# A change to a kernel

A Trainium2 kernel in Tile. Each change is traced through the code before it is run; then its result is given, and at the end why.

## The inputs

From the reference program:

~~~python
D_MODEL = 1024
BATCH = 1
SEQ = 1024
DEPTH = 1
EPS = 1e-6
N_BRANCH = 3
BRANCH_WIDTH = D_MODEL // 2
GLA_HEADS = 4
GLA_DV = BRANCH_WIDTH // GLA_HEADS
GLA_DK = GLA_DV // 2
GLA_RANK = 16
GLA_TAU = 16.0
GLA_CHUNK = 16
GLA_QK = GLA_HEADS * GLA_DK
GLA_V = GLA_HEADS * GLA_DV
SC_WIDTH = BRANCH_WIDTH
CONV_K = 3
DIL_PATTERNS = ((128, 1), (512, 4), (2048, 16))
DIL_GROUPS = len(DIL_PATTERNS)
DIL_HEADS = 4
DIL_HD = BRANCH_WIDTH // DIL_HEADS
DIL_W = DIL_GROUPS * DIL_HEADS * DIL_HD
DIL_BLOCK = 128
ROPE_THETA = 10000.0
D_FF = 2816
IN_SIZES = (GLA_QK, GLA_QK, GLA_V, GLA_V, GLA_RANK,
            SC_WIDTH, SC_WIDTH, SC_WIDTH,
            DIL_W, DIL_W, DIL_W)
IN_COLS = sum(IN_SIZES)
kernel_name = "hybrid_gated_gla_shortconv_dilated_attn"
_drawn_inputs = setup_inputs
def setup_inputs(seed: int = 0) -> dict:
    key = jax.random.key(seed)
    ks = jax.random.split(key, 24)
    f32 = jnp.float32
    def nrm(k, shape, scale):
        return jax.random.normal(k, shape, f32) * scale
    def gain(k, shape):
        return 1.0 + 0.02 * jax.random.normal(k, shape, f32)
    x = jax.random.normal(ks[0], (BATCH, SEQ, D_MODEL), f32)
    offset = jax.random.randint(ks[1], (BATCH, 1), 0, 4096, dtype=jnp.int32)
    positions = (offset + jnp.arange(SEQ, dtype=jnp.int32)[None, :]).astype(jnp.int32)
    return {
        "x": x,
        "positions": positions,
        "w_in": nrm(ks[2], (DEPTH, D_MODEL, IN_COLS), D_MODEL ** -0.5),
        "w_alpha_up": nrm(ks[3], (DEPTH, GLA_RANK, GLA_QK), GLA_RANK ** -0.5),
        "b_alpha": nrm(ks[4], (DEPTH, GLA_QK), 0.1),
        "gla_norm_g": gain(ks[5], (DEPTH, GLA_DV)),
        "sc_conv_w": nrm(ks[6], (DEPTH, CONV_K, SC_WIDTH), CONV_K ** -0.5),
        "w_gate": nrm(ks[7], (DEPTH, D_MODEL, N_BRANCH * D_MODEL), D_MODEL ** -0.5),
        "b_gate": nrm(ks[8], (DEPTH, N_BRANCH * D_MODEL), 0.02),
        "w_branch": nrm(ks[9], (DEPTH, N_BRANCH, BRANCH_WIDTH, D_MODEL), BRANCH_WIDTH ** -0.5),
        "w_mix_out": nrm(ks[10], (DEPTH, D_MODEL, D_MODEL), D_MODEL ** -0.5),
        "pre_mix_g": gain(ks[11], (DEPTH, D_MODEL)),
        "post_mix_g": gain(ks[12], (DEPTH, D_MODEL)),
        "pre_ffn_g": gain(ks[13], (DEPTH, D_MODEL)),
        "post_ffn_g": gain(ks[14], (DEPTH, D_MODEL)),
        "w_ff_gate": nrm(ks[15], (DEPTH, D_MODEL, D_FF), D_MODEL ** -0.5),
        "w_ff_up": nrm(ks[16], (DEPTH, D_MODEL, D_FF), D_MODEL ** -0.5),
        "ff_conv_w": nrm(ks[17], (DEPTH, CONV_K, D_FF), CONV_K ** -0.5),
        "ff_conv_b": nrm(ks[18], (DEPTH, D_FF), 0.02),
        "w_ff_down": nrm(ks[19], (DEPTH, D_FF, D_MODEL), D_FF ** -0.5),
    }
def setup_inputs(seed=0):
    import zlib
    import numpy as np
    out = dict(_drawn_inputs(seed))
    spreads = {}
    factors = {'b_alpha': 3.052,
     'gla_norm_g': 5.73,
     'b_gate': 8.0,
     'post_mix_g': 3.507,
     'pre_ffn_g': 3.299,
     'post_ffn_g': 4.964,
     'ff_conv_b': 4.892}
    for name, (base, spread) in spreads.items():
        noise = np.random.default_rng([zlib.crc32(name.encode()), seed]).standard_normal(out[name].shape)
        drawn = base * np.exp(spread * noise) if base else spread * noise
        out[name] = __import__('jax').numpy.asarray(drawn.astype(out[name].dtype))
    for name, factor in factors.items():
        out[name] = (out[name] * factor).astype(out[name].dtype)
    return out
~~~

## The kernel

This version passes the check below. Parts that the changes do not touch are left out, as marked.

~~~python
import math
from contextlib import ExitStack, nullcontext
import numpy as np
import concourse.bass as bass
from concourse import mybir
from concourse._compat import with_exitstack
F32 = mybir.dt.float32
F32R = mybir.dt.float32r
I32 = mybir.dt.int32
U8 = mybir.dt.uint8
AF = mybir.ActivationFunctionType
OP = mybir.AluOpType
T = 1024
D = 1024
FF = 2816
EPS = 1e-6
HD = 128
SCALE = HD ** -0.5
THETA = 10000.0
IN_COLS = 7696
COL_GQ, COL_GK, COL_GV, COL_GO, COL_A = 0, 256, 512, 1024, 1536
COL_SB, COL_SC, COL_SX = 1552, 2064, 2576
COL_DQ, COL_DK, COL_DV = 3088, 4624, 6160
NEG = -1.0e30
K_ID, K_MA, K_M2, K_INV = 0, 128, 384, 512
K_ALL = 513
M_ID, M_LV = 0, 128
M_ALL = 128 + 7 * 64
C_BG, C_SW, C_FW, C_FB, C_BA = 0, 24, 36, 102, 124
C_ALL = 126
# ... lines 31 to 48 left out
def two_pi_parts():
    parts, rest = [], 2.0 * math.pi
    for _ in range(5):
        e = math.floor(math.log2(rest))
        q = 2.0 ** (e - 5)
        v = math.floor(rest / q) * q
        parts.append(v)
        rest -= v
    parts.append(rest)
    return parts
@with_exitstack
def trunk(ctx: ExitStack, tc, x, positions, w_in, w_alpha_up, b_alpha, gla_norm_g, sc_conv_w,
# ... lines 61 to 63 left out
    V, S, G, PE = nc.vector, nc.scalar, nc.gpsimd, nc.tensor
    main = ctx.enter_context(tc.tile_pool(name="main", bufs=1))
    rawp = ctx.enter_context(tc.tile_pool(name="raw", bufs=3))
    wp = ctx.enter_context(tc.tile_pool(name="wp", bufs=2))
    sm = ctx.enter_context(tc.tile_pool(name="sm", bufs=2))
    psum = ctx.enter_context(tc.tile_pool(name="psum", bufs=1, space=bass.MemoryType.PSUM))
    dram = ctx.enter_context(tc.tile_pool(name="dram", bufs=1, space=bass.MemoryType.DRAM))
    def pt(tag, name):
        return psum.tile([128, 512], F32, name=name, tag=tag,
                         bufs={"g": 4, "s": 2, "t": 1, "o": 1}[tag])
    def slot(tag, shape, dt=F32, name=None):
        return main.tile(shape, dt, name=name or tag, tag=tag)
    d_sig = dram.tile([3 * D, T], F32, name="d_sig")
    d_ysc = dram.tile([512, T], F32, name="d_ysc")
    d_qk = dram.tile([2, 1536, T], F32, name="d_qk")
    d_gqk = dram.tile([512, T], F32, name="d_gqk")
    d_go = dram.tile([8, 128, 512], F32, name="d_go")
    d_v = dram.tile([3, T, 512], F32, name="d_v")
    d_x1 = dram.tile([T, D], F32, name="d_x1")
    d_act = dram.tile([FF, T], F32, name="d_act")
    d_st = [dram.tile([48, 128], F32, name=f"d_st{i}") for i in range(4)]
    d_c = [dram.tile([3, T], F32, name=f"d_c{i}") for i in range(4)]
    cst = main.tile([128, K_ALL], F32, name="cst")
# ... lines 87 to 90 left out
    mk = main.tile([128, M_ALL], U8, name="mk")
    identm = mk[:, :128]
    def row_bcast(dst, src, n, off=0):
        nc.sync.dma_start(dst, bass.AP(tensor=src.tensor, offset=src.offset + off, ap=[[0, 128], [1, n]]))
# ... lines 95 to 103 left out
    eps = main.tile([128, 1], F32, name="eps")
    V.memset(eps, EPS)
    S.activation(sm.tile([128, 1], F32, name="rq"), eps, AF.Sqrt)
    def rstd(ss, n, w=1):
        if w == 2:
            s1 = sm.tile([128, 1], F32, name="rs")
            V.tensor_tensor(s1, ss[:, :1], ss[:, 1:], op=OP.add)
            ss, w = s1, 1
        q = sm.tile([128, w], F32, name="rq")
        S.activation(q, ss, AF.Sqrt, bias=eps, scale=1.0 / n)
        v = sm.tile([128, w], F32, name="rv")
        V.tensor_scalar(v, ss, 1.0 / n, EPS, op0=OP.mult, op1=OP.add)
        r0 = sm.tile([128, w], F32, name="rr")
        V.reciprocal(r0, q)
        t = sm.tile([128, w], F32, name="rt")
# ... lines 119 to 124 left out
        r = sm.tile([128, w], F32, name="ro")
        V.tensor_tensor(r, r0, t, op=OP.mult)
        return r
    def split(h, l, src, eng=V):
        S.activation(h, src, AF.Copy)
        eng.tensor_tensor(l, src, h.bitcast(F32), op=OP.subtract)
    class W:
        pass
    def wload(aps, shape):
        raws = []
        for ap in aps:
            raws.append(rawp.tile([128, shape[0] // len(aps), shape[1]], F32, name="raw", tag="raw"))
            nc.sync.dma_start(raws[-1], ap)
        return raws
    def wunit(aps, shape, pool=None, raws=None, eng=V):
        u = W()
        a, n = shape
        if pool is None:
            u.h = wp.tile([128, a, n], F32R, name="wh", tag="wh")
            u.l = wp.tile([128, a, n], F32R, name="wl", tag="wl")
        else:
            u.h, u.l = pool
        step = a // len(aps)
        for i, ap in enumerate(aps):
            raw = raws[i] if raws else wload([ap], [step, n])[0]
            split(u.h[:, i * step:(i + 1) * step], u.l[:, i * step:(i + 1) * step], raw, eng)
        return u
    def cols_of(src, c0, n=256, k=8):
        v = src.rearrange("(k p) c -> p k c", p=128)
        h = k // 2
        return [v[:, :h, c0:c0 + n], v[:, h:k, c0:c0 + n]], [k, n]
    def wcols(src, c0, n=256, k=8):
        return wunit(*cols_of(src, c0, n, k))
    def gemm_row(ps, u, c0, kw, kx, xs, st, en):
        a, b = u.h[:, kw, c0:c0 + 128], u.l[:, kw, c0:c0 + 128]
        for h in range(2):
            PE.matmul(ps[h], a, xs[h][0][:, kx, :], start=st, stop=False)
        for h in range(2):
            PE.matmul(ps[h], a, xs[h][1][:, kx, :], start=False, stop=False)
        for h in range(2):
            PE.matmul(ps[h], b, xs[h][0][:, kx, :], start=False, stop=en)
    def gemm(wl_, c0, ks, xs, name):
        ps = [pt("g", f"{name}{h}") for h in range(2)]
        wh, wl = wl_
        nk = len(ks)
        for i, (kw, kx) in enumerate(ks):
            st, en = i == 0, i == nk - 1
            a = wh[:, kw, c0:c0 + 128]
# ... lines 173 to 180 left out
    def gemm_by_part(us, xs, name, n, out, tags=(["g"] * 4,) * 2):
        nc_ = 2 * len(us)
        for h in range(2):
            ps = [pt(tags[h][c], f"{name}{h}") for c in range(nc_)]
# ... lines 185 to 195 left out
    def block_sums(B, scratch, Ts):
        f = lambda h, c, j, cs: B[h][c][:, 4 * j:4 * j + 4, cs].bitcast(F32)
        for q in range(2):
# ... lines 199 to 204 left out
            V.tensor_tensor(t1, t1, f(0, 1, 0, cs), op=OP.subtract)
            split(*out(0), t1)
            G.tensor_tensor(f12, f22, f12, op=OP.subtract)
            V.tensor_tensor(f22, f22, t1, op=OP.subtract)
            split(*out(1), f22)
            V.tensor_tensor(t4, f(0, 0, 1, cs), f22, op=OP.subtract)
            G.tensor_tensor(t4, t4, f(0, 1, 1, cs), op=OP.add)
            split(*out(2), f12)
            split(*out(3), t4)
    def seven(src, c0, B, Ts, tmp, dst, use):
        v = src.rearrange("(k p) c -> p k c", p=128)
# ... lines 216 to 219 left out
        for i in range(2):
            sets.append([wp.tile([128, 4, 4, 128], F32R, name=n, tag=n) for n in ("wh", "wl")])
        op = lambda i: (sets[i // 4][0][:, i % 4], sets[i // 4][1][:, i % 4])
        split(*op(0), A11)
        split(*op(1), A12)
        G.tensor_tensor(s1, A21, A22, op=OP.add)
        split(*op(2), s1)
        G.tensor_tensor(s2, s1, A11, op=OP.subtract)
        split(*op(3), s2)
        G.tensor_tensor(s1, A12, s2, op=OP.subtract)
        split(*op(4), s1)
        G.tensor_tensor(A21, A11, A21, op=OP.subtract)
        split(*op(5), A21)
        split(*op(6), A22)
        blk = lambda j, l: (B[l][0][:, 4 * j:4 * j + 4], B[l][1][:, 4 * j:4 * j + 4])
        tt = lambda i: (Ts[i][:, 0], Ts[i][:, 1])
        def prod(ps, a, b, first):
            for k in range(4):
                for n, (x, y) in enumerate(((0, 0), (0, 1), (1, 0))):
                    PE.matmul(ps, a[x][:, k], b[y][:, k], start=first and k == 0 and n == 0,
                              stop=k == 3 and n == 2, skip_group_check=not first)
        X, Y, Z = pt("g", "sX"), pt("s", "sY"), pt("g", "sZ")
        prod(X, op(0), blk(0, 0), True)
# ... lines 243 to 260 left out
        def rest():
            prod(X, op(6), tt(3), False)
            use(1, 0, X)
        pending.append(rest)
    pending = []
    def last_product():
        while pending:
            pending.pop(0)()
    class Ring:
        def __init__(self, aps):
            self.aps, self.n = aps, 0
        def __call__(self, *_):
            self.n += 1
            return self.aps[(self.n - 1) % len(self.aps)]
    def halves_ring(tags=("t0", "t1", "t2")):
        ts = [slot(t, [128, 2, 512], name="ring") for t in tags]
        return Ring([t[:, i] for t in ts for i in range(2)])
    H = [[main.tile([128, 8, 512], F32R, name=f"H{h}{c}", tag=f"H{h}{c}") for c in "hl"] for h in range(2)]
    def to_channels(src, t, dst):
        hh, hl = dst[t // 4]
        c0 = (t % 4) * 128
        for q in range(2):
            p = pt("s", "tr")
            for k in range(4):
                PE.transpose(p[:, k * 128:(k + 1) * 128], src[:, (q * 4 + k) * 128:(q * 4 + k + 1) * 128], ident)
            pv = p.rearrange("p (k t) -> p k t", k=4)
            split(hh[:, q * 4:q * 4 + 4, c0:c0 + 128], hl[:, q * 4:q * 4 + 4, c0:c0 + 128], pv)
    gpre = slot("t0", [128, T], name="gpre")
    xg = [slot("G0", [128, 4, D], name="xg0"), slot("G1", [128, 4, D], name="xg1")]
# ... lines 290 to 302 left out
    for t in range(8):
        xt = xg[t // 4][:, t % 4]
        ss = sm.tile([128, 1], F32, name="ss")
# ... lines 306 to 322 left out
    cols = main.tile([128, C_ALL], F32, name="cols")
# ... lines 324 to 326 left out
    ggl = main.tile([128, 128], F32, name="ggl")
    row_bcast(ggl, gla_norm_g, 128)
    wup = main.tile([32, 256], F32, name="wup")
# ... lines 330 to 333 left out
    TS = [slot(f"G{i}", [128, 2, 4, 512], F32R, name=f"T{i}") for i in range(4)]
    STMP = [fr[:, 3, :512], fr[:, 3, 512:]]
    def gate_out(dt):
        def use(i, l, c, to=None):
            d = dt + i
            o = to if to is not None else (ring() if (i, l) == (1, 0) else c)
            S.activation(o, c, AF.Sigmoid, bias=cols[:, C_BG + d:C_BG + d + 1])
            nc.sync.dma_start(d_sig[d * 128:(d + 1) * 128, l * 512:l * 512 + 512], o)
        return use
# ... lines 343 to 348 left out
        def use_c(i, l, c):
            if (i, l) == (1, 0):
                S.activation(cx[1][:, hs(0)], c, AF.Copy)
        def use_x(i, l, c, jp=jp):
            V.tensor_tensor(cx[i][:, hs(l)], cx[i][:, hs(l)], c, op=OP.mult)
            if (i, l) in ((0, 1), (1, 0)):
                j = 2 * jp + i
                w = [cols[:, C_SW + 4 * a + j:C_SW + 4 * a + j + 1] for a in range(3)]
                S.activation(y[i], cx[i], AF.Copy, scale=w[2])
                V.scalar_tensor_tensor(y[i][:, 1:], cx[i][:, :T - 1], w[1], y[i][:, 1:], op0=OP.mult, op1=OP.add)
                V.scalar_tensor_tensor(y[i][:, 2:], cx[i][:, :T - 2], w[0], y[i][:, 2:], op0=OP.mult, op1=OP.add)
        def use_b(i, l, c, jp=jp):
            V.tensor_tensor(y[i][:, hs(l)], y[i][:, hs(l)], c, op=OP.mult)
            r = (2 * jp + i) * 128
            nc.sync.dma_start(d_ysc[r:r + 128, hs(l)], y[i][:, hs(l)])
# ... lines 364 to 368 left out
    pos = rawp.tile([128, T], I32, name="pos", tag="raw")
# ... lines 370 to 372 left out
    MAGIC = 1.5 * 2.0 ** 23
# ... lines 374 to 377 left out
    PI = 3.14159265
# ... lines 379 to 391 left out
    DIL = (1, 4, 16)
    SW = Ring([fr[:, 2, :512], fr[:, 2, 512:]])
# ... lines 394 to 409 left out
    for ch in range(0, 1536, 256):
        for w, col in enumerate((COL_DQ, COL_DK)):
            seven(w_in2, col + ch, H, TS, STMP, ring, rope_out(w, ch))
    def gla_out(w):
        def use(i, l, c):
            o = ring() if (i, l) == (1, 0) else c
            if w == 0 or o is not c:
                S.activation(o, c, AF.Copy, scale=0.125 if w == 0 else 1.0)
            r = (2 * w + i) * 128
            nc.sync.dma_start(d_gqk[r:r + 128, l * 512:l * 512 + 512], o)
        return use
    seven(w_in2, COL_GQ, H, TS, STMP, ring, gla_out(0))
    seven(w_in2, COL_GK, H, TS, STMP, ring, gla_out(1))
    vops = Ring([wp.tile([128, 2, 4, 256], F32R, name=n, tag=n) for n in ("wh", "wl", "wh", "wl")])
    vsrc = [fr[:, i].rearrange("p (k c) -> p k c", k=4) for i in range(4)]
    vsrc = Ring(vsrc + [rawp.tile([128, 4, 256], F32, name="vsrc", tag="raw") for i in range(3)])
    vout = Ring([slot(t, [128, T], name="vout") for t in ("t0", "t1", "t2")])
    def seven_tok(g):
        v = w_in2.rearrange("(k p) c -> p k c", p=128)
        c0 = COL_DV + 512 * g
        A = {}
# ... lines 431 to 435 left out
        def op(src):
            o = vops()
            split(o[:, 0], o[:, 1], src)
            return o
        def add(o, a, b, how=OP.subtract):
            G.tensor_tensor(o, a, b, op=how)
            return o
        blk = lambda j, l: (H[l][0][:, 4 * j:4 * j + 4], H[l][1][:, 4 * j:4 * j + 4])
        tt = lambda i: (TS[i][:, 0], TS[i][:, 1])
        def prod(ps, a, b, first):
            for t in range(4):
                o = ps[t // 2][:, t % 2 * 256:t % 2 * 256 + 256]
                ts = slice(t * 128, t * 128 + 128)
                for k in range(4):
                    for n, (x, y) in enumerate(((0, 0), (1, 0), (0, 1))):
                        PE.matmul(o, b[y][:, k, ts], a[:, x, k], start=first and t % 2 == 0 and k == 0 and n == 0,
                                  stop=k == 3 and n == 2, skip_group_check=not first or t % 2 == 1)
        def copy(c, ps):
            for h in range(2):
                S.activation(c[:, h * 512:h * 512 + 512], ps[h], AF.Copy)
        def plus(c, ps):
            for h in range(2):
                V.tensor_tensor(c[:, h * 512:h * 512 + 512], c[:, h * 512:h * 512 + 512], ps[h], op=OP.add)
        def store(c, i, l):
            nc.sync.dma_start(d_v[g, l * 512:l * 512 + 512, i * 256:i * 256 + 256].rearrange("(t p) e -> p t e", p=128),
                              c.rearrange("p (t e) -> p t e", t=4))
        X = [pt("g", "vX") for h in range(2)]
# ... lines 463 to 466 left out
        Y = [pt("s", "vY") for h in range(2)]
# ... lines 468 to 470 left out
        Z = [pt("g", "vZ") for h in range(2)]
# ... lines 472 to 484 left out
        def rest():
            prod(X, o, tt(3), False)
            c21 = vout()
            copy(c21, X)
            store(c21, 1, 0)
# ... lines 490 to 494 left out
    PQ = slot("G1", [128, 4, T], name="gPQ")
    for j in range(4):
        nc.sync.dma_start(qk[:, j], d_gqk[j * 128:(j + 1) * 128])
    wa_raw = rawp.tile([128, 8, 16], F32, name="wa_raw", tag="raw")
    wa = rawp.tile([128, 8, 32], F32R, name="wa", tag="raw")
    nc.sync.dma_start(wa_raw, w_in2.rearrange("(k p) c -> p k c", p=128)[:, :, COL_A:COL_A + 16])
    split(wa[:, :, :16], wa[:, :, 16:], wa_raw)
    alow = slot("t0", [32, T], name="alow")
    ps = [pt("g", "al") for h in range(2)]
# ... lines 504 to 531 left out
    def tok_piece(u, name, tp):
        p = pt("g", name).rearrange("p (a c) -> p a c", a=2)
        for a in range(2):
            t = 2 * tp + a
            hh, hl = H[t // 4]
            cs = slice((t % 4) * 128, (t % 4) * 128 + 128)
            for k in range(8):
                PE.matmul(p[:, a], hh[:, k, cs], u.h[:, k], start=k == 0, stop=False)
                PE.matmul(p[:, a], hh[:, k, cs], u.l[:, k], start=False, stop=False)
                PE.matmul(p[:, a], hl[:, k, cs], u.h[:, k], start=False, stop=k == 7)
        return p
    def pieces():
        for n in range(2):
            u = wcols(w_in2, COL_GV + n * 256)
            for tp in (2, 3, 0, 1):
                S.activation(gv[:, 2 * tp:2 * tp + 2, n * 256:n * 256 + 256], tok_piece(u, "gvp", tp), AF.Copy)
                yield
        for n in range(2):
            u = wcols(w_in2, COL_GO + n * 256)
            for tp in (2, 3, 0, 1):
# ... lines 552 to 556 left out
                nc.sync.dma_start(d_go[n * 4 + tp], sg)
                yield
    Sb = slot("G2", [128, 8, 4, 128], name="Sb")
    G.memset(Sb, 0.0)
# ... lines 561 to 565 left out
    def gla_diag():
        for bp in range(4):
            for w in range(2):
                bs = slice(w * 64, w * 64 + 64)
                p = pt("s", "gd").rearrange("p (c i) -> p c i", i=128)
                for c in range(4):
                    ts = slice((2 * bp + c // 2) * 128, (2 * bp + c // 2) * 128 + 128)
                    PE.matmul(p[:, c], qk[bs, 2 + c % 2, ts], qk[bs, c % 2, ts], start=True, stop=True)
                V.copy_predicated(Sb[:, 2 * bp:2 * bp + 2].rearrange("p b (a w) i -> p w (b a) i", w=2)[:, w],
                                  identm[:, None, :].to_broadcast([128, 4, 128]), p)
# ... lines 576 to 609 left out
    gla_diag()
    next(more)
    for l in range(7):
        gla_level(l)
        for _ in range(2 if l else 3):
            next(more, None)
    for _ in more:
        pass
    def again(src, j, hi, lo, eng=V):
        raw = rawp.tile([128, T], F32, name="yr", tag="raw")
        nc.sync.dma_start(raw, src[j * 128:(j + 1) * 128])
        split(hi, lo, raw, eng)
    yh, yl, zh, zl = [main.tile([128, 4, T], F32R, name=f"y{t}", tag=t) for t in ("H0h", "H0l", "H1h", "H1l")]
    for j in range(4):
        again(d_ysc, j, zh[:, j], zl[:, j], G)
    b4 = slot("G4", [128, 4, T], name="dE")
    wps = Ring([wp.tile([128, 2, 4, 256], F32R, name=n, tag=n) for n in ("wh", "wl")])
    m01 = [wp.tile([128, 2, T], F32, name="m01", tag=n) for n in ("wh", "wl")]
    m01 = [t[:, i] for t in m01 for i in range(2)] + [b4[:, i] for i in range(4)]
    dec = sm.tile([128, 2, 8], F32, name="dec", bufs=1)
# ... lines 630 to 635 left out
    for bp in range(4):
        p = pt("s", "kT")
        for bb in range(2):
            for a in range(2):
                PE.transpose(p[:, bb * 256 + a * 128:bb * 256 + a * 128 + 128],
                             PQ[:, 2 + a, (2 * bp + bb) * 128:(2 * bp + bb) * 128 + 128], ident)
        S.activation(kin[:, 2 * bp:2 * bp + 2], p.rearrange("p (b c) -> p b c", c=256), AF.Copy)
    ssg = sm.tile([128, 32], F32, name="ssg", bufs=1)
# ... lines 644 to 651 left out
            if b:
                PE.matmul(p, qk[bs, h // 2, b * 128:b * 128 + 128], state[bs, h // 2], start=False, stop=True)
        if b < 7:
            p2 = pt("s", "gst")[:, :256].rearrange("p (a e) -> p a e", a=2)
            for h in range(4):
                bs = slice((h % 2) * 64, (h % 2) * 64 + 64)
                PE.matmul(p2[bs, h // 2], kin[:, b, h * 64:h * 64 + 64], gv[:, b, h * 128:h * 128 + 128],
                          start=True, stop=True)
            new = states[:, b % 2]
            for a in range(2):
                if b:
                    V.scalar_tensor_tensor(new[:, a], state[:, a], dec[:, a, b:b + 1], p2[:, a],
                                           op0=OP.mult, op1=OP.add)
                else:
                    V.tensor_copy(new[:, a], p2[:, a])
            state = new
        for h in range(4):
            S.activation(gv[:, b, h * 128:h * 128 + 128], po[h % 2][:, h // 2], AF.Square,
                         accum_out=ssg[:, 4 * b + h:4 * b + h + 1])
        for w in range(2):
            V.tensor_copy(gv[:, b].rearrange("p (a w e) -> p a w e", w=2, e=128)[:, :, w], po[w])
    rg = rstd(ssg, 128, 32)
    for n in range(2):
        for tp in range(4):
            sg = gsg()
            nc.sync.dma_start(sg, d_go[n * 4 + tp])
            y4 = gv[:, 2 * tp:2 * tp + 2, n * 256:n * 256 + 256].rearrange("p b (h e) -> p b h e", h=2)
            r4 = rg.rearrange("p (b h) -> p b h", h=4)[:, 2 * tp:2 * tp + 2, 2 * n:2 * n + 2]
            V.tensor_tensor(y4, y4, r4[:, :, :, None].to_broadcast([128, 2, 2, 128]), op=OP.mult)
            sgv = sg.rearrange("p (a c) -> p a c", a=2)
            G.tensor_tensor(sgv, sgv, gv[:, 2 * tp:2 * tp + 2, n * 256:n * 256 + 256], op=OP.mult)
            pT = pt("s", "yT")
            for h in range(2):
                for a in range(2):
                    PE.transpose(pT[:, h * 256 + a * 128:h * 256 + a * 128 + 128], sgv[:, a, h * 128:h * 128 + 128], ident)
            ts = slice(tp * 256, tp * 256 + 256)
            split(yh[:, 2 * n:2 * n + 2, ts], yl[:, 2 * n:2 * n + 2, ts], pT.rearrange("p (h t) -> p h t", h=2))
    b0 = slot("G0", [128, 4, T], name="dA")
    b1 = slot("G1", [128, 4, T], name="dB")
    b2 = slot("G2", [128, 4, T], name="dC")
    b3 = slot("G3", [128, 4, T], name="dD")
    QK = Ring([b0[:, i] for i in range(4)] + [b1[:, i] for i in range(2)])
    VB = Ring([b2[:, i] for i in range(4)])
    OT = [b3[:, i] for i in range(4)] + [b1[:, i] for i in (2, 3)]
    SP = [slot(t, [128, 2, 512], name="sp") for t in ("t0", "t2")]
    SP = Ring([t[:, i] for t in SP for i in range(2)])
    PTs = slot("t1", [128, 2, 512], name="pts")
    def own(ap, g, h=None):
        return ap if g == 0 else ap.rearrange("p (m r) -> p r m", r=DIL[g])
    ORDER = [(j, g) for j in range(4) for g in (0, 1, 2)]
    qs, ks, vs = [[None] * 12 for _ in range(3)]
    def load_qk(n, w):
        j, g = ORDER[n]
        dst = QK()
        r = (g * 4 + j) * 128
        if g == 2 and w == 0:
            for h in range(2):
                nc.sync.dma_start(dst.rearrange("p (r h m) -> p h r m", h=2, r=16)[:, h],
                                  d_qk[w, r:r + 128, h * 512:h * 512 + 512].rearrange("p (r m) -> p r m", r=16))
        else:
            nc.sync.dma_start(dst, d_qk[w, r:r + 128])
        (qs, ks)[w][n] = dst
    def load_v(n):
        j, g = ORDER[n]
        dst = VB().rearrange("p (b e) -> p b e", b=8)
        v = d_v[g][:, j * 128:j * 128 + 128]
        if g == 0:
            nc.sync.dma_start(dst, v.rearrange("(b p) e -> p b e", p=128))
        elif g == 1:
            for h in range(2):
                nc.sync.dma_start(dst[:, h::2], v[h * 512:h * 512 + 512].rearrange("(p r) e -> p r e", r=4))
        else:
            w = v.rearrange("(m b r) e -> r m b e", b=8, r=2)
            for r in range(2):
                nc.sync.dma_start(dst[r * 64:r * 64 + 64], w[r])
        vs[n] = dst
    def keys(x, g, b0, b1):
        if g == 0:
            return x[:, b0 * 128:b1 * 128]
        if g == 1:
            return x.rearrange("p (h r m) -> p r h m", h=2, r=4)[:, b0 // 2, b0 % 2:b0 % 2 + b1 - b0]
        return x.rearrange("p (h r m) -> p r h m", h=2, r=16)[:, 2 * b0:2 * b0 + 2]
    stats = [None] * 4
    steps = {}
    def place(s):
        return (s // 4, s % 4, *ORDER[s // 4])
    def scores(s):
        n, bp, j, g = place(s)
        if s % 12 == 0:
            stats[j] = sm.tile([128, 48], F32, name="st", bufs=3)
        st_ = stats[j]
        q, k = qs[n], ks[n]
        ps = pt("s", "ds").rearrange("p (b m) -> p b m", b=2)
        sb = SP().rearrange("p (b m) -> p b m", b=2)
        prev = [(b > 0 if g == 0 else b % 2 == 1) if g < 2 else False for b in (2 * bp, 2 * bp + 1)]
        for bb in range(2):
            b = 2 * bp + bb
            lo = 0 if prev[bb] else 128
            PE.matmul(ps[:, bb, lo:], q[:, b * 128:b * 128 + 128] if g == 2 else keys(q, g, b, b + 1), keys(k, g, b - 1 + lo // 128, b + 1), start=True, stop=True)
        for bb in range(2):
            b = 2 * bp + bb
            lo = 0 if prev[bb] else 128
            m = mask2 if g == 2 else maskA[:, lo:]
            cm = g * 16 + b
            V.tensor_tensor_reduce(out=sb[:, bb, lo:], in0=ps[:, bb, lo:], in1=m, scale=1.0, scalar=-3.0e38,
                                   op0=OP.add, op1=OP.max, accum_out=st_[:, cm:cm + 1])
            nm = sm.tile([128, 1], F32, name="nm", bufs=4)
            V.tensor_scalar(nm, st_[:, cm:cm + 1], -SCALE, None, op0=OP.mult)
            S.activation(sb[:, bb, lo:], sb[:, bb, lo:], AF.Exp, bias=nm, scale=SCALE,
                         accum_out=st_[:, cm + 8:cm + 9])
        steps[s] = sb, prev
    def turn(s):
        sb, prev = steps[s]
        pT = pt("to"[s % 2], "pT")
        parts = [(bb, w) for bb in range(2) for w in range(2) if w == 1 or prev[bb]]
        for i, (bb, w) in enumerate(parts):
            PE.transpose(pT[:, i * 128:i * 128 + 128], sb[:, bb, w * 128:w * 128 + 128], ident)
        S.activation(PTs[:, s % 2, :len(parts) * 128], pT[:, :len(parts) * 128], AF.Copy)
        steps[s] = parts, prev
    def values(s):
        n, bp, j, g = place(s)
        parts, prev = steps.pop(s)
        if bp % 2 == 0:
            steps["po"] = pt("g", "po")
        po = steps["po"]
        for i, (bb, w) in enumerate(parts):
            b = 2 * bp + bb
            c = (b % 4) * 128
            PE.matmul(po[:, c:c + 128], vs[n][:, b - 1 + w], PTs[:, s % 2, i * 128:i * 128 + 128],
                      start=w == 0 or not prev[bb], stop=w == 1)
        if bp % 2 == 1:
            ot = OT[j % 2 * 3 + g]
            hf = bp // 2
            if g == 0:
                S.activation(ot[:, hf * 512:hf * 512 + 512], po, AF.Copy)
            else:
                m = DIL[g] // 2
                S.activation(own(ot, g)[:, hf * m:hf * m + m], po.rearrange("p (r m) -> p r m", r=m), AF.Copy)
    def combine(j):
        st_, VT, RR, out = stats[j], places["vt"], places["rr"], places["yd"][j]
        ot = OT[j % 2 * 3:j % 2 * 3 + 3]
        pS = pt("t", "pS")
        PE.transpose(pS[:48, :128], st_, ident)
        sT = VT[:48, :128]
        V.tensor_copy(sT, pS[:48, :128])
        nc.sync.dma_start(d_st[j], sT)
        R = RR[:, :768].rearrange("p (g s i) -> p g s i", g=3, s=2)
        dv = d_st[j].rearrange("(g s b) i -> g (s b i)", g=3, s=2)
        yield
        for g in range(3):
            r = DIL[g]
            nc.sync.dma_start(R[:8, g].rearrange("p s (r m) -> p (s r) m", r=r),
                              dv[g].rearrange("(s r q m) -> q (s r) m", s=2, r=r, q=8))
        yield
        yield
        tok = lambda g, s: R[:8, g, s].rearrange("p (r m) -> p m r", r=DIL[g])
        as_ = lambda ap, g: ap.rearrange("p (m r) -> p m r", r=DIL[g])
        M, Dn = RR[:8, 768:896], RR[:8, 896:]
        V.tensor_tensor(as_(M, 1), as_(R[:8, 0, 0], 1), tok(1, 0), op=OP.max)
        V.tensor_tensor(as_(M, 2), as_(M, 2), tok(2, 0), op=OP.max)
        cw = VT[:8, 128:512].rearrange("p (g i) -> p g i", g=3)
        for g in range(3):
            V.tensor_tensor(as_(cw[:, g], g), tok(g, 0), as_(M, g), op=OP.subtract)
        S.activation(cw, cw, AF.Exp, scale=SCALE)
        yield
        for g in range(3):
            V.tensor_tensor(tok(g, 1), tok(g, 1), as_(cw[:, g], g), op=OP.mult)
        V.tensor_tensor(as_(Dn, 1), as_(R[:8, 0, 1], 1), tok(1, 1), op=OP.add)
        V.tensor_tensor(as_(Dn, 2), as_(Dn, 2), tok(2, 1), op=OP.add)
        V.reciprocal(M, Dn)
        V.tensor_tensor(cw, cw, M[:, None, :].to_broadcast([8, 3, 128]), op=OP.mult)
        nc.sync.dma_start(d_c[j].rearrange("g (q i) -> q g i", i=128), cw)
        yield
        cbs = places["cb"] + [out]
        for g in range(3):
            dc = d_c[j][g]
            nc.sync.dma_start(cbs[g], bass.AP(tensor=dc.tensor, offset=dc.offset, ap=[[0, 128], [1, T]]))
        yield
        for g in range(3):
            V.tensor_tensor(ot[g], ot[g], cbs[g], op=OP.mult)
            if g:
                V.tensor_tensor(ot[g] if g == 1 else out, ot[g - 1], ot[g], op=OP.add)
            yield
    halves_of = lambda a, b: [(a[:, :, h * 512:h * 512 + 512], b[:, :, h * 512:h * 512 + 512]) for h in range(2)]
    SG = Ring([b1[:, 0], b1[:, 1]])
    def branch_unit(b, dp):
        u = W()
        o = wps()
        u.h, u.l = o[:, 0], o[:, 1]
        raw = rawp.tile([128, 4, 256], F32, name="raw", tag="raw")
        nc.sync.dma_start(raw, w_br2[b * 512:b * 512 + 512].rearrange("(k p) c -> p k c", p=128)[:, :, dp * 256:dp * 256 + 256])
        split(u.h, u.l, raw)
        return u
    EARLY = 20
    PACE = [1] * 16 + [0, 1] * 16
    units, sigs = {}, {}
    def ahead(i):
        if i < 24 and i not in sigs:
            b, d = (1, 0, 2)[i // 8], i % 8
            if d % 2 == 0:
                units[i // 2] = branch_unit(b, d // 2)
            sigs[i] = SG() if b == 2 else rawp.tile([128, T], F32, name="sg", tag="raw")
            nc.sync.dma_start(sigs[i], d_sig[b * D + d * 128:b * D + (d + 1) * 128])
    def proj(i0, X, first):
        for d in range(8):
            i = i0 + d
            b = (1, 0)[i // 8]
            ahead(i)
            u, sg = units[i // 2], sigs[i]
            ps = [pt("g", f"p{b}{h}") for h in range(2)]
            for k in range(4):
                gemm_row(ps, u, d % 2 * 128, k, k, X, k == 0, k == 3)
                if k == 1 and i < 15:
                    ahead(i + 1)
                if k < 3:
                    yield
            o = m01[d] if first else sg
            for h in range(2):
                hs = slice(h * 512, h * 512 + 512)
                V.tensor_tensor(o[:, hs], sg[:, hs], ps[h], op=OP.mult)
            if not first:
                G.tensor_tensor(m01[d], m01[d], sg, op=OP.add)
            yield
    places = {}
    def filler():
        yield from proj(0, halves_of(zh, zl), True)
        t = [main.tile([128, 4, T], F32, name=f"c{t}", tag=t) for t in ("H1h", "H1l")]
        places["cb"] = [t[0][:, i] for i in range(2)]
        places["rr"] = t[0][:, 2]
        places["vt"] = t[0][:, 3]
        places["yd"] = [t[1][:, i] for i in range(4)]
        yield from proj(8, halves_of(yh, yl), False)
    rest = filler()
    for _ in range(EARLY):
        next(rest)
    for n in range(2):
        load_qk(n, 0)
        load_qk(n, 1)
        load_v(n)
    last = [None]
    def queued(f, *a):
        n0 = len(nc.cur_bb.bb.instructions)
        with tc.issue_after(last[0]) if last[0] is not None else nullcontext():
            f(*a)
        last[0] = next((i for i in reversed(nc.cur_bb.bb.instructions[n0:]) if i.engine == mybir.EngineType.PE), last[0])
    queued(scores, 0)
    queued(scores, 1)
    queued(next, rest)
    queued(scores, 2)
    queued(next, rest)
    queued(turn, 0)
    sums = []
    for s in range(48):
        if s < 47:
            queued(turn, s + 1)
        if PACE[s]:
            queued(next, rest, None)
        if s + 3 < 48:
            queued(scores, s + 3)
        queued(values, s)
        for _ in range(PACE[s] - 1):
            queued(next, rest, None)
        n = s // 4 + 2
        if s % 4 == 0 and n < 12:
            load_qk(n, 0)
            load_qk(n, 1)
            load_v(n)
        if s % 12 == 11:
            sums.append(combine(s // 12))
        if sums and places and s < 47:
            queued(next, sums[0], None)
            if sums[0].gi_frame is None:
                sums.pop(0)
    dh = slot("G0", [128, 4, T], F32R, name="dh")
    dl = slot("G2", [128, 4, T], F32R, name="dl")
    X2 = halves_of(dh, dl)
    for c in sums[:-1]:
        for _ in c:
            pass
    for i, _ in enumerate(sums[-1]):
        queued(next, rest, None)
        if i < 3:
            split(dh[:, i], dl[:, i], places["yd"][i])
    split(dh[:, 3], dl[:, 3], places["yd"][3])
    for _ in rest:
        pass
    Mg = [[main.tile([128, 8, 512], F32R, name=f"M{h}{c}", tag=f"H{h}{c}") for c in "hl"] for h in range(2)]
    def merge(d, ps):
        m = sigs[16 + d]
        for h in range(2):
            hs = slice(h * 512, h * 512 + 512)
            V.tensor_tensor(m[:, hs], m[:, hs], ps[h], op=OP.mult)
            V.tensor_tensor(m[:, hs], m[:, hs], m01[d][:, hs], op=OP.add)
            split(Mg[h][0][:, d], Mg[h][1][:, d], m[:, hs])
    ahead(16)
    ahead(17)
    ps = [[pt("g", f"p2{h}") for h in range(2)] for _ in range(2)]
    for ks_ in (range(3), range(3, 4)):
        for d in range(2):
            for k in ks_:
                gemm_row(ps[d], units[8], d * 128, k, k, X2, k == 0, k == 3)
    for d in range(8):
        ahead(16 + d + 1)
        if d > 1:
            p = gemm((units[8 + d // 2].h, units[8 + d // 2].l), d % 2 * 128, [(k, k) for k in range(4)], X2, "p2")
        merge(d, p if d > 1 else ps[d])
    v = w_mix2.rearrange("(k p) c -> p k c", p=128)
    mixw = [[None, None], [None, None]]
    def mix_unit(n, i, tag=None):
        pool = None
        if tag:
            w = slot(tag, [128, 2, 4, 512], F32R, name="mw")
            pool = w[:, 0], w[:, 1]
        mixw[n][i] = wunit([v[:, 4 * i + 2 * j:4 * i + 2 * j + 2, n * 512:n * 512 + 512] for j in range(2)], [4, 512],
                           pool=pool)
    mix_unit(0, 0)
    mix_unit(0, 1, "G3")
    mix_unit(1, 0)
    mix_unit(1, 1, "G4")
    gb = slot("G2", [128, 4, T], name="gb")
    row_bcast(gb[:, 0], post_mix_g, D)
    row_bcast(gb[:, 1], pre_ffn_g, D)
    F = [None, None]
    def mix_tile(t):
        hh, hl = Mg[t // 4]
        cs = slice((t % 4) * 128, (t % 4) * 128 + 128)
        ps = [pt("g", "mx") for n in range(2)]
        for n, k in [(n, k) for n in range(2) for k in range(8)]:
            wh, wl = mixw[n][k // 4].h[:, k % 4], mixw[n][k // 4].l[:, k % 4]
            PE.matmul(ps[n], hh[:, k, cs], wh, start=k == 0, stop=False)
            PE.matmul(ps[n], hh[:, k, cs], wl, start=False, stop=False)
            PE.matmul(ps[n], hl[:, k, cs], wh, start=False, stop=k == 7)
        return ps
    def norms(t, ps):
        xt = slot("t0", [128, D], name="xt")
        nc.sync.dma_start(xt, x2[t * 128:(t + 1) * 128])
        x1 = gb[:, 2 + t % 2]
        ss2 = sm.tile([128, 2], F32, name="ss2")
        h2 = slot(("t1", "t2")[t % 2], [128, D], name="h2")
        for n in range(2):
            S.activation(h2[:, n * 512:n * 512 + 512], ps[n], AF.Square, accum_out=ss2[:, n:n + 1])
        r = rstd(ss2, D, 2)
        for n in range(2):
            ns = slice(n * 512, n * 512 + 512)
            V.scalar_tensor_tensor(x1[:, ns], ps[n], r, gb[:, 0, ns], op0=OP.mult, op1=OP.mult)
        V.tensor_tensor(x1, x1, xt, op=OP.add)
        nc.sync.dma_start(d_x1[t * 128:(t + 1) * 128], x1)
        ss = sm.tile([128, 1], F32, name="ss")
        S.activation(h2, x1, AF.Square, accum_out=ss)
        r = rstd(ss, D)
        V.scalar_tensor_tensor(h2, x1, r, gb[:, 1], op0=OP.mult, op1=OP.mult)
        return h2
    def into_channels(t, h2):
        if t == 0:
            F[0] = [slot("G0", [128, 8, 512], F32R, name="F0h"), slot("G1", [128, 8, 512], F32R, name="F0l")]
        if t == 4:
            F[1] = [main.tile([128, 8, 512], F32R, name=f"F1{c}", tag=f"H0{c}") for c in "hl"]
        to_channels(h2, t, F)
    ps = mix_tile(0)
    for t in range(8):
        h2 = norms(t, ps)
        if t < 7:
            ps = mix_tile(t + 1)
        into_channels(t, h2)
    NCH = 11
    fb = slot("G2", [128, 4, T], name="fb")
    FT = [slot(t, [128, 2, 4, 512], F32R, name="FT") if t[0] == "G" else
          main.tile([128, 2, 4, 512], F32R, name="FT", tag=t) for t in ("H1h", "H1l", "G4", "G3")]
    def conv(ft, y, ps, hs=(0, 1)):
        w = [cols[:, C_FW + 22 * a + ft:C_FW + 22 * a + ft + 1] for a in range(3)]
        for h in hs:
            yy = y[:, h * 512:h * 512 + 512]
            S.activation(yy, ps[h], AF.Copy, scale=w[2])
            V.scalar_tensor_tensor(yy[:, 1:], ps[h][:, :511], w[1], yy[:, 1:], op0=OP.mult, op1=OP.add)
            V.scalar_tensor_tensor(yy[:, 2:], ps[h][:, :510], w[0], yy[:, 2:], op0=OP.mult, op1=OP.add)
            if h:
                V.scalar_tensor_tensor(yy[:, :1], ps[0][:, 511:], w[1], yy[:, :1], op0=OP.mult, op1=OP.add)
                V.scalar_tensor_tensor(yy[:, :2], ps[0][:, 510:], w[0], yy[:, :2], op0=OP.mult, op1=OP.add)
            S.activation(yy, yy, AF.Gelu_apprx_tanh, bias=cols[:, C_FB + ft:C_FB + ft + 1])
    first = [wcols(w_fg2, 0), wcols(w_fu2, 0)]
    pg = [[None, None], [None, None]]
    ys = [slot(t, [128, T], name="fy") for t in ("t0", "t1")]
    def gate_or_value(c, h, ps):
        f = c % 2
        if c < 2:
            pg[f][h] = ps
            conv(f, ys[f], pg[f], (h,))
        else:
            hs = slice(h * 512, h * 512 + 512)
            V.tensor_tensor(ys[f][:, hs], ys[f][:, hs], ps, op=OP.mult)
            if h:
                nc.sync.dma_start(d_act[f * 128:(f + 1) * 128], ys[f])
    gemm_by_part(first, F, "fg", 512, gate_or_value, [["g", "g", "t", "o"]] * 2)
    block_sums(F, fb, FT)
    ring = halves_ring()
    yring = Ring([fb[:, i] for i in (0, 1, 3)])
    STMP = [fb[:, 2, :512], fb[:, 2, 512:]]
    for c in range(1, NCH):
        got = {}
        y = [yring(), yring()]
        def use_g(i, l, ap, c=c, y=y, got=got):
            got[i, l] = ap
            if (i, l) in ((0, 1), (1, 0)):
                conv(2 * c + i, y[i], (got[i, 0], got[i, 1]))
        def use_u(i, l, ap, c=c, y=y):
            hs = slice(l * 512, l * 512 + 512)
            V.tensor_tensor(y[i][:, hs], y[i][:, hs], ap, op=OP.mult)
            if (i, l) in ((0, 1), (1, 0)):
                r = (2 * c + i) * 128
                nc.sync.dma_start(d_act[r:r + 128], y[i])
        seven(w_fg2, c * 256, F, FT, STMP, ring, use_g)
        seven(w_fu2, c * 256, F, FT, STMP, ring, use_u)
    last_product()
    acc = [main.tile([128, 2, 4, 512], F32, name="acc", tag=t) for t in ("H1h", "H1l")]
    C11, C12, C21, C22 = [t[:, i] for t in acc for i in range(2)]
    srcs = []
    for t in ("G0", "G1", "H0h"):
        u = slot(t, [128, 2, 2, 2, 512], name="src")
        srcs.append([u[:, i] for i in range(2)])
    tmps = [slot(t, [128, 2, 512], name="tmp") for t in ("t0", "t1", "t2")]
    pairs = Ring([(*u, t[:, 0], t[:, 1]) for u, t in zip(srcs, tmps)])
    places = [wp.tile([128, 4, 512], F32R, name=n, tag=n) for n in ("wh", "wl")]
    fb = slot("H0l", [128, 2, 4, 512], F32R, name="ops")
    places += [fb[:, i] for i in range(2)]
    places += [wp.tile([128, 4, 512], F32R, name=n, tag=n) for n in ("wh", "wl")]
    for t in ("G2", "G4", "G3"):
        fb = slot(t, [128, 2, 4, 512], F32R, name="ops")
        places += [fb[:, i] for i in range(2)]
    places = Ring(places)
    gpost = rawp.tile([128, D], F32, name="gpost", tag="raw")
    row_bcast(gpost, post_ffn_g, D)
    last_x1, order, taken = [], [], {}
    LEAD = 3
    behind = []
    def finish(t, ys):
        xt = rawp.tile([128, D], F32, name="x1r", tag="raw") if t < 4 else last_x1[t - 4]
        nc.sync.dma_start(xt, d_x1[t * 128:(t + 1) * 128])
        ss2 = sm.tile([128, 2], F32, name="ss2")
        for n in (1, 0):
            S.activation(pt("t", "sq"), ys[n], AF.Square, accum_out=ss2[:, n:n + 1])
        r = rstd(ss2, D, 2)
        for n in range(2):
            ns = slice(n * 512, n * 512 + 512)
            V.scalar_tensor_tensor(ys[n], ys[n], r, gpost[:, ns], op0=OP.mult, op1=OP.mult)
            (V if t >= 6 else G).tensor_tensor(ys[n], ys[n], xt[:, ns], op=OP.add)
            nc.sync.dma_start(out2[t * 128:(t + 1) * 128, ns], ys[n])
    def down(cs, first, last):
        n = len(cs)
        src = [pairs() for c in cs]
        v2 = [[d_act[(2 * c + f) * 128:(2 * c + f + 1) * 128] for f in range(2)] for c in cs]
        w2 = [[w_fd2[(2 * c + f) * 128:(2 * c + f + 1) * 128] for f in range(2)] for c in cs]
        for f in range(2):
            for j in range(n):
                for x, v in zip(src[j][:2], (v2, w2)):
                    nc.sync.dma_start(x[:, f].rearrange("p a t -> p (a t)"), v[j][f])
        def operands(i, j):
            a, b, s, t = src[j]
            a11, a21, a12, a22 = a[:, 0, 0], a[:, 0, 1], a[:, 1, 0], a[:, 1, 1]
            b11, b12, b21, b22 = b[:, 0, 0], b[:, 0, 1], b[:, 1, 0], b[:, 1, 1]
            def sub(o, x, y, eng=G, op=OP.subtract):
                if eng is not G:
                    eng.tensor_tensor(o, x, y, op=op)
                    return
                with tc.issue_after(behind[0].ins) if behind else nullcontext():
                    behind[:] = [eng.tensor_tensor(o, x, y, op=op)]
            eb = V if first else G
# ... lines 1118 to 1138 left out
        def product(i):
            ops = []
            order.append(i)
            for j in range(n):
                o = places()
                for x, p in enumerate(operands(i, j)):
                    with tc.issue_after(taken[order[-1 - LEAD]].ins) if len(order) > LEAD and order[-1 - LEAD] in taken else nullcontext():
                        split(o[:, 2 * x], o[:, 2 * x + 1], p)
                ops.append(o)
            return ops
        def tile(ps, ops, t, start):
            ts = slice(t * 128, t * 128 + 128)
            for j, o in enumerate(ops):
                for x, (a, b) in enumerate(((0, 2), (0, 3), (1, 2))):
                    PE.matmul(ps, o[:, a, ts], o[:, b], start=start and j == 0 and x == 0,
                              stop=j == n - 1 and x == 2, skip_group_check=not start)
        def into(c, t, ps, fresh=False):
            if first and fresh:
                return S.activation(c[:, t], ps, AF.Copy)
            return V.tensor_tensor(c[:, t], c[:, t], ps, op=OP.add)
        if last:
            last_x1[:] = [src[j][i][:, f].rearrange("p a t -> p (a t)") for j in range(2) for f in (1, 0) for i in range(2)][:4]
        X = [pt("g", "fX") for t in range(4)]
# ... lines 1162 to 1167 left out
        Y = side()
# ... lines 1169 to 1172 left out
        Z = side()
# ... lines 1174 to 1187 left out
        def p7(t):
            tile(X[t], o7, t, False)
            taken[7] = into(C22, t, X[t])
# ... lines 1191 to 1202 left out
_INS = ['x', 'positions', 'w_in', 'w_alpha_up', 'b_alpha', 'gla_norm_g', 'sc_conv_w', 'w_gate', 'b_gate',
        'w_branch', 'w_mix_out', 'pre_mix_g', 'post_mix_g', 'pre_ffn_g', 'post_ffn_g',
        'w_ff_gate', 'w_ff_up', 'ff_conv_w', 'ff_conv_b', 'w_ff_down']
_OUTS = [((1, 1024, 1024), 'float32')]
def kernel(**inputs):
# ... lines 1208 to 1214 left out
    for name, a in given:
        arrays[f"in_{name}_dram"] = a
        args.append(nc.dram_tensor(f"in_{name}_dram", a.shape, mybir.dt.from_np(a.dtype), kind="ExternalInput").ap())
    for i, (shape, dtype) in enumerate(_OUTS):
        dt = mybir.dt.from_np(np.dtype(dtype))
        args.append(nc.dram_tensor(f"out_{i}_dram", shape, dt, kind="ExternalOutput").ap())
    with _tile.TileContext(nc) as tc:
        trunk(tc, *args)
    r = _run(nc, [arrays], core_ids=[0])
    return r.results[0]["out_0_dram"]
~~~

## The check

Each version is built for the chip and then run in the instruction-level simulator with its race detector on. The run must end, and the outputs must be finite and agree with the reference within bounds. A version can fail by a data race, a semaphore race, a deadlock, NaN or inf, wrong values, a read of memory that it has not written, or a refusal by the build. The simulator fills memory that was never written with NaN and refuses most reads of bytes that still belong to an earlier tile. Tile gives a tile its slot at its first write; tiles of one tag take their slots in the order in which the code first writes them, while other ready work may be reordered; a deadlock over slots is found when the kernel is built.

## Change 1, to the kernel above

~~~diff
--- before.py
+++ after.py
@@ -829,9 +829,10 @@
         yield
         for g in range(3):
             V.tensor_tensor(ot[g], ot[g], cbs[g], op=OP.mult)
+            yield
             if g:
                 V.tensor_tensor(ot[g] if g == 1 else out, ot[g - 1], ot[g], op=OP.add)
-            yield
+                yield
     halves_of = lambda a, b: [(a[:, :, h * 512:h * 512 + 512], b[:, :, h * 512:h * 512 + 512]) for h in range(2)]
     SG = Ring([b1[:, 0], b1[:, 1]])
     def branch_unit(b, dp):
@@ -840,7 +841,7 @@
         u.h, u.l = o[:, 0], o[:, 1]
         raw = rawp.tile([128, 4, 256], F32, name="raw", tag="raw")
         nc.sync.dma_start(raw, w_br2[b * 512:b * 512 + 512].rearrange("(k p) c -> p k c", p=128)[:, :, dp * 256:dp * 256 + 256])
-        split(u.h, u.l, raw)
+        split(u.h, u.l, raw, G)
         return u
     EARLY = 20
     PACE = [1] * 16 + [0, 1] * 16
@@ -901,6 +902,11 @@
     queued(next, rest)
     queued(turn, 0)
     sums = []
+    def nextof(c):
+        with tc.high_priority():
+            n0 = len(nc.cur_bb.bb.instructions)
+            queued(next, c, None)
+        return len(nc.cur_bb.bb.instructions) > n0
     for s in range(48):
         if s < 47:
             queued(turn, s + 1)
@@ -919,7 +925,7 @@
         if s % 12 == 11:
             sums.append(combine(s // 12))
         if sums and places and s < 47:
-            queued(next, sums[0], None)
+            nextof(sums[0])
             if sums[0].gi_frame is None:
                 sums.pop(0)
     dh = slot("G0", [128, 4, T], F32R, name="dh")
@@ -928,10 +934,12 @@
     for c in sums[:-1]:
         for _ in c:
             pass
-    for i, _ in enumerate(sums[-1]):
+    i = 0
+    while nextof(sums[-1]):
         queued(next, rest, None)
-        if i < 3:
-            split(dh[:, i], dl[:, i], places["yd"][i])
+        i += 1
+        if i <= 3:
+            split(dh[:, i - 1], dl[:, i - 1], places["yd"][i - 1])
     split(dh[:, 3], dl[:, 3], places["yd"][3])
     for _ in rest:
         pass
~~~

### Trace

1. The hunks, in order.
- Hunk 1, `combine`: the last loop now yields after each multiply and after each add. It touches `ot` (views of `b3`, tag G3, and `b1[:, 2:4]`, tag G1), `cbs` and `out` (`places["yd"][j]`, tag H1l). The number of yields changes.
- Hunk 2, `branch_unit`: the subtract in `split` moves from VectorE to GpSimd. It reads `raw` (tag "raw") and `u.h`, and writes `u.l` (`wps`, tags wh, wl).
- Hunk 3: new `nextof`, which advances a generator under `tc.high_priority()` and returns whether any instruction was traced.
- Hunk 4: the main loop calls `nextof(sums[0])` and ignores the result.
- Hunk 5: the drain of `sums[-1]` becomes `while nextof(sums[-1])`, with the splits into `dh`, `dl` (tags G0, G2) inside it.

2. Hunk 2, legality. `eng.tensor_tensor(l, src, h.bitcast(F32), op=OP.subtract)` has `src` = `raw` in `rawp` and `h`, `l` in `wp`, all SBUF. The Trainium skill, "GPSIMD Engine Reference", bars PSUM operands on this engine, and none appears here. The dtypes are F32 in and F32R out, the same signature as `again(d_ysc, j, zh[:, j], zl[:, j], G)`. The subtract reads `h` written by ScalarE, a cross-engine dependency that Tile turns into a wait. Its GpSimd neighbour `G.tensor_tensor(m01[d], m01[d], sg, op=OP.add)` touches other bytes. This hunk changes timing only.

3. Segments of the new `combine`, one per `next`:
- 1: `PE.transpose(pS...)`, the copy to `sT`, the DMA to `d_st[j]`.
- 2: three DMAs into `R`.
- 3: the stretch between the two consecutive lines `yield` / `yield`. It traces no instruction.
- 4: the max, subtract and Exp.
- 5: weights, and the DMA to `d_c[j]`.
- 6: three broadcast DMAs into `cbs`.
- 7: multiply g=0. 8: multiply g=1. 9: add into `ot[1]`. 10: multiply g=2. 11: add into `out`.
- 12: the generator finishes.

The old version had 9 segments and finished on call 10. The new one has 11 and finishes on call 12.

4. When is `places` set? `filler` first runs `proj(0, ...)`, which yields 4 times per `d`, 32 in all, and `places` is filled on call 33. Calls of `next(rest)`: `EARLY` = 20, plus 2 before the loop, gives 22. `PACE[s]` is 1 for s < 16, so after step s the count is 23 + s. Call 33 falls at s = 10, before the first `sums.append` at s = 11.

5. Does the longer `combine` fall behind in the main loop? `combine(0)` is appended at s = 11 and advanced in the same trip, so call k falls at s = 10 + k. Segment 11 is at s = 21, and the finishing call is at s = 22, where `gi_frame is None` pops it. `combine(1)` starts at s = 23, finishes at s = 34 and is popped. `combine(2)` starts at s = 35, and its call 12 is at s = 46, which still meets `s < 47`. The main loop ignores the return value, so the empty segment 3 does no harm there. At s = 47 `combine(3)` is appended and not advanced, so `sums[:-1]` is empty.

6. Are the `ot` buffers overwritten before `combine` reads them? `OT[j % 2 * 3 + g]` is reused by j + 2. `values` writes it for j = 2 from s = 25, and `combine(0)` last reads `OT[0:3]` at s = 21. For j = 3 the writes start at s = 37, and `combine(1)` last reads at s = 33. Trace order is right in both cases. The shared `rr`, `vt` and `cb` places are used by one `combine` at a time, since each is popped before the next starts. `stats` has `bufs=3`: `stats[3]` is created in `scores(36)` at s = 33, long after `stats[0]` was read at s = 11.

7. Hunks 3 and 4, `tc.high_priority()`. It is not described in the material at hand. A priority changes the order among ready work, and the data dependencies stay tracked by Tile. `queued` still chains the TensorE instruction of segment 1 behind `last[0]`. Nothing in the finding below rests on this call.

8. Hunk 5, the drain of `combine(3)`, run by hand.
- Call 1: segment 1 traces three instructions. If the count `len(nc.cur_bb.bb.instructions)` grows, `nextof` returns True. Then `i` = 1 and `split(dh[:, 0], dl[:, 0], places["yd"][0])` runs.
- Call 2: segment 2 traces three DMAs and returns True. `i` = 2, and `yd[1]` is split.
- Call 3: segment 3 runs from one `yield` to the next. The count equals `n0`, and `nextof` returns False.

The loop ends with `i` = 2. The old `for i, _ in enumerate(sums[-1])` ended only on exhaustion of the generator. The new test takes an empty segment for the end. `queued` already depends on that same list growing at trace time to find the last TensorE instruction. If it did not grow, the loop would end even earlier.

9. What is left untraced? No later line advances `sums[-1]`. `for _ in rest` drains `filler` only. So segments 4 to 11 of `combine(3)` are never emitted, including the two writes of `out` = `places["yd"][3]`: the DMA `nc.sync.dma_start(cbs[g], ...)` with `cbs[2]` = `out`, and the final add. The split for `i` = 3 is also skipped, so `dh[:, 2]` and `dl[:, 2]` get no writer.

10. The first read that meets this. Directly after the loop stands `split(dh[:, 3], dl[:, 3], places["yd"][3])`, whose first instruction is `S.activation(h, src, AF.Copy)` on `t[1][:, 3]`. Tile `t[1]` is `main.tile([128, 4, T], F32, name="cH1l", tag="H1l")`, with one slot. The earlier tile of tag H1l is `zl`, F32R `[128, 4, T]`, the same 4 × 1024 × 4 = 16384 bytes per partition. `again(d_ysc, 3, zh[:, 3], zl[:, 3], G)` wrote row 3, bytes 12288 to 16383. Under the name `cH1l`, rows 0 to 2 are written by `combine(0)` to `combine(2)`, and row 3 only by `combine(3)`, which stopped at segment 3. Those bytes still belong to `zl`, and the simulator refuses such a read.

11. The second unwritten read. `gemm_row(ps[d], units[8], d * 128, k, k, X2, ...)` with k = 2 reads `dh[:, 2]` and `dl[:, 2]`. Those are slots of G0 and G2, last written as `b0` (`dA`, the q/k ring) and `b2` (`dC`, the v ring). This is also stale data of an earlier tile.

12. Can the build stop first? `cH1l`, `dh` and `dl` each have a first write (segment 6 of `combine(0)`, and the split at `i` = 1), so each gets its slot. `pS` of `combine(3)` is written and read in segment 1 and is released. `d_c[3]` is neither written nor read. `OT[3:6]` is written and left unread, which blocks nothing. The order of first writes per tag is unchanged, so no slot cycle follows from the printed lines. The left-out parts (`gemm`, `rstd` and others) do not decide this.

13. Weighing. Hunks 1 to 4 keep the values and the trace order. Hunk 5 stops at the empty segment on every schedule, because the loop runs in Python at trace time. The read of `places["yd"][3]` and the reads of `dh[:, 2]`, `dl[:, 2]` hit bytes owned by `zl`, `dA` and `dC`. Wrong values would follow only if those reads were allowed. The forecast is a refused read of bytes that still hold another tile's data, with a build-time refusal as the lesser possibility.

Verdict before the run: it reads memory that it has not written, or goes out of bounds (chance of passing: 2 in 100).

### Result

The version read memory that it had not written, or went out of bounds.

~~~text
RuntimeError: Attempt to read data for sbuf tensor cH1l_8069 (id: 377) accessed memory that's potentially conflicting with
  - yH1l_7216 (line 622, id: 309)
~~~

## Trying a fix

Step 10 of the trace found this: reader cH1l_8069 (id 377) is `places["yd"]`, and yH1l_7216 (line 622, id 309) is `zl`, still owning row 3. `nextof` must report whether the generator is unfinished; repairing it keeps both `yield` lines of `combine`.

~~~diff
--- before.py
+++ after.py
@@ -905,7 +905,6 @@
     def nextof(c):
         with tc.high_priority():
-            n0 = len(nc.cur_bb.bb.instructions)
             queued(next, c, None)
-        return len(nc.cur_bb.bb.instructions) > n0
+        return c.gi_frame is not None
     for s in range(48):
         if s < 47:
~~~

The drain now runs its body after each of the 11 yields and ends at call 12, so segments 4 to 11 write `places["yd"][3]` and the third split writes `dh[:, 2]` and `dl[:, 2]`. The main loop ignores the return value. No buffer is added. A fault from high priority on the newly traced segments could have been hidden, but the same segments of three earlier `combine` generators were already built, so this risk is small. Chance of passing: 92 in 100.

The patched version passed the check.

The run confirms that ending the drain on `gi_frame` removes the refused read; the patched version was not run on a chip. The patch cures the fault: the untraced segments and the skipped split are emitted again. It adds no ordering and gives up no part of the change. Removing one of the two consecutive `yield` lines in `combine` would also mend it by the code, provided that the instruction count grows at trace time, which no run shows by itself. No run tested the GpSimd subtract or `tc.high_priority()` alone.

## Why change 1 failed

The rule is the check's: most reads of bytes that still belong to an earlier tile are refused, this one among them. Before the change `enumerate(sums[-1])` ran to exhaustion, whatever a segment traced, so row 3 of `places["yd"]` was written before its read, and the third split wrote `dh[:, 2]` and `dl[:, 2]` before theirs. By the code, a chip would use stale data for two of the four blocks of `X2` and give wrong output (not run).

The trace in hindsight. Step 8 decided it by running the drain to the empty third segment, and step 10 named the pair of tiles that the message reports. The result settles step 8's condition only so far as the loop ended early. It also shows that the build accepted `tc.high_priority()` and the GpSimd subtract (steps 7, 2, 12). Step 2's legality rested partly on the matching `again(..., G)` call. Step 13 is false where it says that hunks 1 to 4 keep the trace order: hunk 1's extra yields trace each add one call after its multiply, so the adds and the later multiply move past other work of the main loop, as step 5's own count implies. The finding does not rest on that sentence. The second fault, step 11's unwritten `dh[:, 2]` and `dl[:, 2]`, was not reported and is absent in the patched version, where `i` reaches 3.

To carry over. When a loop that drains a generator gets a new end test, run it by hand over every segment, including empty ones between consecutive `yield` lines. Then check that each slice read afterwards has been written under its own tile's name.
